# A change to a kernel

A Trainium2 kernel in Tile. Each change is traced through the code before it is run; then its result is given, and at the end why.

## The inputs

From the reference program:

~~~python
D_MODEL = 1024
BATCH = 1
SEQ = 256
DEPTH = 2
HEAD_DIM = 64
N_MIXERS = 2
MOBA_HEADS = 16
MOBA_BLOCK = 256
MOBA_TOPK = 3
MOBA_Q_CHUNK = 32
DIL_GROUPS = ((128, 1), (512, 4), (2048, 16))
DIL_HEADS_PER_GROUP = 4
DIL_HEADS = DIL_HEADS_PER_GROUP * len(DIL_GROUPS)
DIL_BLOCK = 128
D_FF = 4 * D_MODEL
ROPE_THETA = 10000.0
LN_EPS = 1e-5
DEEPNORM_ALPHA = (2.0 * DEPTH) ** 0.25
DEEPNORM_BETA = (8.0 * DEPTH) ** -0.25
N_LAYERS_A = (DEPTH + N_MIXERS - 1) // N_MIXERS
N_LAYERS_B = DEPTH // N_MIXERS
kernel_name = "hybrid_moba_dilated_sqrelu_deepnorm"
_drawn_inputs = setup_inputs
def setup_inputs(seed: int = 0) -> dict:
    key = jax.random.key(seed)
    ks = jax.random.split(key, 12)
    f32 = jnp.float32
    moba_w = MOBA_HEADS * HEAD_DIM
    dil_w = DIL_HEADS * HEAD_DIM
    x = jax.random.normal(ks[0], (BATCH, SEQ, D_MODEL), f32)
    moba_w_qkv = jax.random.normal(ks[1], (N_LAYERS_A, D_MODEL, 3 * moba_w), f32) * D_MODEL ** -0.5
    moba_w_o = jax.random.normal(ks[2], (N_LAYERS_A, moba_w, D_MODEL), f32) * (moba_w ** -0.5 * DEEPNORM_BETA)
    dil_w_qkv = jax.random.normal(ks[3], (N_LAYERS_B, D_MODEL, 3 * dil_w), f32) * D_MODEL ** -0.5
    dil_w_o = jax.random.normal(ks[4], (N_LAYERS_B, dil_w, D_MODEL), f32) * (dil_w ** -0.5 * DEEPNORM_BETA)
    mlp_w_in = jax.random.normal(ks[5], (DEPTH, D_MODEL, D_FF), f32) * D_MODEL ** -0.5
    mlp_w_out = jax.random.normal(ks[6], (DEPTH, D_FF, D_MODEL), f32) * (D_FF ** -0.5 * DEEPNORM_BETA)
    ln_mix_g = 1.0 + 0.02 * jax.random.normal(ks[7], (DEPTH, D_MODEL), f32)
    ln_mix_b = 0.02 * jax.random.normal(ks[8], (DEPTH, D_MODEL), f32)
    ln_mlp_g = 1.0 + 0.02 * jax.random.normal(ks[9], (DEPTH, D_MODEL), f32)
    ln_mlp_b = 0.02 * jax.random.normal(ks[10], (DEPTH, D_MODEL), f32)
    return {"x": x, "moba_w_qkv": moba_w_qkv, "moba_w_o": moba_w_o,
            "dil_w_qkv": dil_w_qkv, "dil_w_o": dil_w_o,
            "mlp_w_in": mlp_w_in, "mlp_w_out": mlp_w_out,
            "ln_mix_g": ln_mix_g, "ln_mix_b": ln_mix_b,
            "ln_mlp_g": ln_mlp_g, "ln_mlp_b": ln_mlp_b}
def setup_inputs(seed=0):
    import zlib
    import numpy as np
    out = dict(_drawn_inputs(seed))
    spreads = {}
    factors = {}
    for name, (base, spread) in spreads.items():
        noise = np.random.default_rng([zlib.crc32(name.encode()), seed]).standard_normal(out[name].shape)
        drawn = base * np.exp(spread * noise) if base else spread * noise
        out[name] = __import__('jax').numpy.asarray(drawn.astype(out[name].dtype))
    for name, factor in factors.items():
        out[name] = (out[name] * factor).astype(out[name].dtype)
    return out
~~~

## The kernel

This version passes the check below. Parts that the changes do not touch are left out, as marked.

~~~python
from contextlib import ExitStack
import concourse.bass as bass
import concourse.tile as tile
from concourse import mybir
from concourse._compat import with_exitstack
F32 = mybir.dt.float32
F32R = mybir.dt.float32r
BF16 = mybir.dt.bfloat16
AF = mybir.ActivationFunctionType
ALU = mybir.AluOpType
P = 128
S = 256
D = 1024
KT = D // P
DFF = 4096
NH0 = 16
NH1 = 12
HD = 64
NG = 3
DEPTH = 2
ALPHA = (2.0 * DEPTH) ** 0.25
EPS = 1e-5
SCALE = HD ** -0.5
NEG = -1.0e30
HUGE = 3.0e38
NCH = DFF // 512
NX = (1, 1)
TAIL = (6, 4, 6, 6)
NHI, NLO = 10, 10
ADD_ENG = "DVE"
ORDER0 = "qk-0 qk-1 x-0 v-0 s-0 x-1 qk-2 o-0 s-1 g-0 qk-3 o-1 s-2 b-0 s-3 v-1 t-2 p-3"
HEAD1 = '00'
STEPS = (
    "f20 fd0 f21 f30 fc0 f40 f31 f41 fa0 fd1 f80 fa1 f90 A4 f50 f81 f51 Aa Ad fc1 ba f70 bd b4 A2 fb0 f91 "
    "b2 ac fe0 f71 fe1 A3 f60 bc ff0 f61 b3 ff1 Ae fb1 A6 a7 be b6 A8 o1 b7 b8 ob o0 o9 z O5 Of",
    "f20 f21 fd0 f30 fc0 f40 fd1 f41 fa0 f80 f31 f81 f50 fa1 f51 Ad f90 Aa A4 fc1 ba f70 b4 f71 bd A2 b2 "
    "f91 ac fe0 fe1 fb0 f60 A3 bc ff0 b3 ff1 f61 A5 fb1 Ae a7 b5 be A6 O9 o1 b7 Ab b6 bb z Of o0 o8",
)
BY_DMA = ({2, 6, 8, 14}, {2, 5, 6, 10, 14})
FAR = (
    {("f", 7, 0), ("f", 10, 1), ("f", 12, 0), ("f", 12, 1), ("f", 14, 1), ("o", 1, 1), ("s", 6, 0), ("s", 10, 0)},
    {("s", 2, 1), ("s", 5, 2), ("f", 2, 1), ("f", 7, 0), ("f", 11, 0), ("f", 14, 1), ("s", 10, 0), ("s", 14, 0)},
)
FAR_W = {0, 12, 14, 16, 21, 32, 34, 35, 36, 39, 43, 48, 53, 57}
GB_AT, MASK_AT = "fc1", "f21"
SQUARES = ("AAAAAAAAAAAAAAAA", "AAAAAAAAAAAAAAAA")
CAST = (frozenset({("o", 9, 0), ("s", 10, 0)}), frozenset({("o", 12, 0)}))
CAST_W = frozenset({20})
TWICE = (frozenset({2}), frozenset({6}))
def kinds_of(i):
    at = {int(x[1], 16): x[0] for x in STEPS[i].split() if x[0] in "oOaAGM"}
    return [at[p].replace("a", "s").replace("A", "S") for p in range(DFF // 256)]
ORDER1 = "qk-0 qk-1 s-0 s-1 gb-0 v-01 qk-2 p-0 v-10 v-11 s-2 p-3"
HEADS1 = (0, 4, 8, 1, 5, 9, 2, 6, 10, 3, 7, 11)
OTAGS = {"o": "acc", "p": "tp", "t": "tp"}
HOMES = (("ta", "ta"), ("pt0", "pt1"))
NTA = 5
NRAW = 7
NFIRST = 6
PER = 1024 // (NFIRST * P)
HELD, HELD_ON = 3, 2
BEHIND = {(0, 2): 64, (1, 0): 384, (1, 2): 1}
STAGE_HOME = (("raw", NRAW),) * 4 + (("g", 1), ("b", 1)) + (("tok", 2),) * 2
STAGE_PARTS = (
    ((1, 3, NFIRST), ("DVE", "ACT", "ACT"), ((0, 1, "SP"), (2, 3, "ACT"))),
    ((2, NFIRST), ("DVE", "ACT"), ((0, 1, "SP"), (2, 2, "ACT"))),
    ((2, NFIRST), ("ACT", "ACT"), ((0, 1, "SP"), (2, 2, "SP"))),
    ((NFIRST,), ("ACT",), ((0, 1, "SP"),)),
)
WARM = (512,) * 6 + (384,)
AHEAD = {'turn': (1.0, 4.0), 'head': (0.5, 0.5), 'score': (3.0, 2.5, 3.0, 3.0, 3.0, 3.0, 3.0), 'prob': (-1.0, 5.0, -1.0, -1.0, -1.0, -1.0), 'weigh': 0.0, 'square': -1.0}
BEGIN = {"SP": 0.74, "DVE": 0.86, "ACT": 0.76, "POOL": 1.2, "PE": 0.78}
LAT = 0.14
LATS = {("DVE", "DVE"): 0.12, ("DVE", "POOL"): 0.2}
PE_OUT, PE_IN = 0.25, 0.4
PE_COLD = 5.3
ISSUE, FETCH = 0.47, 1.27
BURST = 18.0
RATES = ((2.4, 380e3), (3.0, 270e3), (4.6, 235e3), (5.5, 120e3), (BURST, 390e3), (1e9, 270e3))
LANDED = (0.55, 1.6)
def latency(p, q):
    if p.eng == "SP":
        return LANDED[p.end > BURST]
    if p.eng == "PE":
        return 0.0 if q.eng == "PE" else PE_OUT
    return PE_IN if q.eng == "PE" else LATS.get((p.eng, q.eng), LAT)
def landed(o, t, bus):
    if o.eng == "POOL":
        bus = max(t + DMA_FETCH, bus) + o.xfer / 370e3
        return bus, max(bus, t + (DMA_CASTS if o.xfer % 2 else DMA_LANDS))
    t = max(t + FETCH, bus)
    t += o.xfer / next(rate for until, rate in RATES if t < until)
    return t, t
class Buf:
    def __init__(self, pool, shape, dtype, tag, name):
        self.pool, self.shape, self.dtype, self.tag, self.name = pool, shape, dtype, tag, name
        self.real = None
        self.state = {}
        self.left = 0
        self.ops = []
        self.held = False
        self.reader = None
    @property
    def t(self):
        if self.real is None:
            self.real = self.pool.tile(self.shape, self.dtype, tag=self.tag, name=self.name)
        return self.real
class Op:
    __slots__ = ("n", "eng", "cost", "fn", "preds", "succs", "bufs", "due", "wait", "ready", "end", "xfer", "early", "ahead")
class Plan:
    def __init__(self):
        self.ops = []
        self.caps = {}
        self.queue = {}
        self.first = {}
        self.reused = []
    def buf(self, pool, shape, dtype, tag, cap, name):
        b = Buf(pool, shape, dtype, tag, name)
        self.caps[tag] = cap
        q = self.queue.setdefault(tag, [])
        q.append(b)
        if tag in REUSE and len(q) > cap:
            self.reused.append((b, q[-1 - cap]))
        self.first.setdefault(tag, b)
        return b
    def op(self, eng, cost, fn, reads=(), writes=(), xfer=0.0, early=0.0, ahead=0.0):
        o = Op()
        o.n, o.eng, o.cost, o.fn, o.xfer = len(self.ops), eng, cost, fn, xfer
        o.early, o.ahead = early, ahead
        o.preds, o.succs, o.bufs = set(), [], set()
        for group, is_write in ((reads, False), (writes, True)):
            for item in group:
                b, key = item if isinstance(item, tuple) else (item, None)
                o.bufs.add(b)
                for k, st in b.state.items():
                    if key is None or k is None or k == key:
                        if st[0] is not None:
                            o.preds.add(st[0])
                        if is_write:
                            o.preds.update(st[1])
                st = b.state.setdefault(key, [None, []])
                if is_write:
                    if key is None:
                        b.state = {None: [o, []]}
                    else:
                        st[0], st[1] = o, []
                else:
                    st[1].append(o)
        o.preds.discard(o)
        for p in o.preds:
            p.succs.append(o)
        for b in o.bufs:
            b.left += 1
            b.ops.append(o)
        self.ops.append(o)
        return o
    def order(self):
        clock = {e: BEGIN[e] for e in ("PE", "SP")}
        bus = 0.0
        for o in self.ops:
            t = max([clock.get(o.eng, 0.0)] + [p.end + latency(p, o) for p in o.preds])
            o.end = t + o.cost
            if o.eng in clock:
# ... lines 164 to 168 left out
        after = {}
# ... lines 170 to 173 left out
        for o in reversed(self.ops):
            for q in after.get(o.n, ()):
                d = q.due - o.cost - latency(o, q)
                o.due = d if o.due is None else min(o.due, d)
            for q in o.succs:
                d = q.due - o.cost - latency(o, q)
                o.due = d if o.due is None else min(o.due, d)
            if o.due is None:
                o.due = t - o.early
        engines = sorted({o.eng for o in self.ops})
        free = {e: BEGIN[e] for e in engines}
        bus = 0.0
        ring = [0.0] * DMA_RING
        cand = {e: [] for e in engines}
        slots = {tag: [0.0] * cap for tag, cap in self.caps.items()}
        done = []
        for o in self.ops:
            o.wait = len(o.preds)
            o.ready = 0.0
            if not o.wait:
                cand[o.eng].append(o)
        loads = [o for o in self.ops if o.eng == "SP"]
        def start_of(o):
            s = max(o.ready, free[o.eng])
            if o.xfer and o.eng == "POOL":
                s = max(s, ring[-DMA_RING])
            need = {}
            for b in o.bufs:
                if not b.held:
                    need.setdefault(b.tag, []).append(b)
                elif b.tag in BANKS and o.eng != "PE" and b.reader and b.reader.eng != o.eng:
                    s = max(s, b.reader.end + latency(b.reader, o))
            for tag, bs in need.items():
                q = self.queue[tag]
                spare = 0
                if {id(b) for b in q[: len(bs)]} != {id(b) for b in bs}:
                    if tag not in LOOSE:
                        return None
                    spare = 1
                if len(slots[tag]) < len(bs) + spare:
                    return None
                s = max(s, sorted(slots[tag])[len(bs) - 1])
            return s
        total = len(self.ops)
        while len(done) < total:
            best = None
            for e in engines:
                lst = [(start_of(o), o) for o in cand[e] if e != "SP" or o is loads[0]]
                lst = [x for x in lst if x[0] is not None]
                if not lst:
                    continue
                first = min(s for s, _ in lst)
                s, o = min((x for x in lst if x[0] <= first), key=lambda x: (x[1].due + (x[1].cost if x[1].eng != "PE" and x[0] < BURST else 0.0), x[1].n))
                if e in PATIENT:
                    worst = PATIENT[e]
                    now, ready = s, o
                    for s2, o2 in lst:
                        if now < s2 < now + ready.cost and o2.due < ready.due:
                            waits = max(s2 - o2.due, s2 + o2.cost - ready.due)
                            runs = max(now - ready.due, now + ready.cost - o2.due)
                            if runs - waits > max(worst, IDLE * (s2 - now)):
                                worst, s, o = runs - waits, s2, o2
                if best is None or s < best[0]:
                    best = (s, o)
            assert best is not None
            s, o = best
            cand[o.eng].remove(o)
            if o.eng == "SP":
                loads.pop(0)
            for b in o.bufs:
                if not b.held:
                    slots[b.tag].remove(min(slots[b.tag]))
                    self.queue[b.tag].remove(b)
                    b.held = True
            cost = o.cost * 2 if o.eng == "PE" and s < PE_COLD else o.cost
            free[o.eng] = s + cost
            o.end = s + cost
            if o.xfer:
                bus, o.end = landed(o, s, bus)
                if o.eng == "POOL":
                    ring.append(o.end)
            done.append((s, o.n, o))
            for b in o.bufs:
                if o.eng != "PE":
                    b.reader = o
                b.left -= 1
                b.last = max(getattr(b, "last", 0.0), o.end + (PE_OUT if o.eng == "PE" else LAT))
                if not b.left:
                    slots[b.tag].append(b.last)
            for q in o.succs:
                q.wait -= 1
                q.ready = max(q.ready, o.end + latency(o, q))
                if not q.wait:
                    cand[q.eng].append(q)
        done.sort(key=lambda x: x[:2])
        return [o for _, _, o in done]
    def emit(self):
        ops = self.order()
        for tag in LAYOUT:
            self.first[tag].t
        for o in ops:
            o.fn()
LOOSE = ("tp",)
BANKS = ("tp", "acc")
REUSE = ("tp", "ta", "acc")
DMA_ISSUE, DMA_FETCH, DMA_LANDS, DMA_CASTS, DMA_RING = 1.0, 2.0, 8.4, 5.0, 6
CELLS = [("v", 4)] * 4 + [("q0hi", 1), ("q0lo", 1), ("q1hi", 1), ("q1lo", 1)] + [("sc0", 4)] * 4 + [("sc1", 4)] * 4 + [
    ("pt0", 2), ("pt1", 2)] * 2
BIG = [("ahi", 3), ("alo", 3)] * 2
LAYOUT = (
    "bst mx sm mv rstd ta raw whi wlo g b xs0 xs1 tok m1 ahi alo ropet q0hi q0lo q1hi q1lo v sc1 sc0 pt0 pt1 ident"
).split()
LAST_SPANS = (
    ("POOL", 0, 128, (0,), "ACT"), ("DVE", 128, 384, (0,), "SP"), ("DVE", 512, 384, (1, 2), "SP"),
    ("DVE", 896, 128, (2,), "ACT"),
)
PATIENT = {'DVE': 0.1, 'ACT': 0.1}
IDLE = 0.6
@with_exitstack
def tile_trunk(
    ctx: ExitStack,
    tc: tile.TileContext,
    x: bass.AP,
    xw0: bass.AP,
    wqk0: bass.AP,
    wv0: bass.AP,
    wo0: bass.AP,
    wqk1: bass.AP,
    wv1a: bass.AP,
    wv1b: bass.AP,
    wo1: bass.AP,
    win: bass.AP,
    wout: bass.AP,
    lng: bass.AP,
    lnb: bass.AP,
    rope0: bass.AP,
# ... lines 310 to 314 left out
):
# ... lines 316 to 319 left out
    sb = ctx.enter_context(tc.tile_pool(name="sb", bufs=1))
    ps_pool = ctx.enter_context(tc.tile_pool(name="ps", bufs=1, space=bass.MemoryType.PSUM))
    class Bufs:
        def __init__(self, pl, bufs):
            self.pl, self.bufs = pl, bufs
        def tile(self, shape, dtype, tag, name):
            return self.pl.tile(shape, dtype, tag=tag, name=name, bufs=self.bufs)
    def mk(shape, dt, tag, bufs, space=None):
        uid[0] += 1
        return plan.buf(Bufs(space or sb, bufs), shape, dt, tag, bufs, f"{tag}_{uid[0]}")
    def psum(tag):
        return mk([P, 512], F32, tag, 4, ps_pool)
    def f32(ap):
        return ap.bitcast(F32)
    def act(n, aps=0, sbuf=False):
        return n / 1200 + (0.093 if sbuf else 0.055) + 0.093 * aps
    def dve(n, aps=0, fast=False):
        return n / (1920 if fast else 960) + 0.07 + 0.06 * aps
    def dma(dst, src, reads=(), writes=(), nbytes=0, eng="SP"):
        queue = nc.sync if eng == "SP" else nc.scalar
        op(eng, ISSUE, lambda: queue.dma_start(dst(), src), reads, writes, xfer=nbytes)
    def split(n, src, hi, lo, r, whi, wlo, sbuf=False, hi_eng="ACT"):
        if hi_eng == "ACT":
            op("ACT", act(n, sbuf=sbuf), lambda: nc.scalar.activation(hi(), src(), AF.Copy), r, whi)
        else:
            op("DVE", dve(n), lambda: nc.vector.tensor_copy(hi(), src()), r, whi)
        op(
            "DVE", dve(n),
            lambda: nc.vector.tensor_tensor(lo(), src(), f32(hi()), op=ALU.subtract), list(r) + list(whi), wlo,
        )
    def mm(out_ap, lhsT, rhs, start, stop):
        nc.tensor.matmul(out_ap, lhsT, rhs, start=start, stop=stop)
    class W:
        pass
    def cast_in(hi, src):
        op("POOL", DMA_ISSUE, lambda: nc.gpsimd.dma_start(hi.t, src), (), [(hi, 0)], xfer=P * 1024 * 4 - 1)
    def add_in(lo, hi, src, keys=()):
        op("ACT", act(1024, sbuf=True), lambda: nc.scalar.activation(lo.t, f32(hi.t), AF.Copy, scale=-1.0), [(hi, 0)], [(lo, 0)])
        op("POOL", DMA_ISSUE, lambda: nc.gpsimd.dma_start(lo.t, src(), accum_op=ALU.add), keys, [(lo, 0)], xfer=P * 1024 * 8)
    def load_far(src):
        w = W()
        w.hi = mk([P, 1024], F32R, "whi", NHI)
        w.lo = mk([P, 1024], F32R, "wlo", NLO)
        cast_in(w.hi, src)
        add_in(w.lo, w.hi, lambda: src)
        return w
    loads = [0]
    def load_w(src):
        loads[0] += 1
        return load_as(src, loads[0] - 1 in FAR_W, loads[0] - 1 in CAST_W)
    def load_near(src, cast=False):
        w = W()
        w.raw = mk([P, 1024], F32, "raw", NRAW)
        w.hi = mk([P, 1024], F32R, "whi", NHI)
        w.lo = mk([P, 1024], F32R, "wlo", NLO)
        dma(lambda: w.raw.t, src, (), [(w.raw, 0)], P * 1024 * 4)
        if cast:
            cast_in(w.hi, src)
            low_part(w.raw, w.hi, w.lo, [(w.raw, 0)])
        else:
            split(1024, lambda: w.raw.t, lambda: w.hi.t, lambda: w.lo.t, [(w.raw, 0)], [(w.hi, 0)], [(w.lo, 0)], sbuf=True)
        return w
    def load_as(src, far, cast):
        return load_far(src) if far else load_near(src, cast)
    def low_part(raw, hi, lo, keys):
        tt(1024, lambda: lo.t, lambda: raw.t, lambda: f32(hi.t), ALU.subtract, [*keys, (hi, 0)], [(lo, 0)])
    xs = [mk([P, 4, 2, S], F32R, f"xs{i}", 1) for i in range(2)]
    class Stage:
        def __init__(self, kt, hi, lo):
            self.kt, self.hi, self.lo = kt, hi, lo
            self.raw = mk([P, D], F32, *STAGE_HOME[kt])
            ends, self.engines, loads = STAGE_PARTS[min(kt, len(STAGE_PARTS) - 1)]
            cuts = [S] + [S + n * P for n in ends]
            self.parts = list(zip([0] + cuts[:-1], cuts))
            if kt == HELD:
                raw, c = stages[0].raw, stages[0].parts[HELD_ON][0]
                op("POOL", 0.1, lambda: nc.gpsimd.tensor_copy(self.raw.t[:, 0:1], raw.t[:, c : c + 1]), [(raw, HELD_ON)], [(self.raw, 0)])
            for first, last, eng in loads:
                if (kt, first) in BEHIND:
                    n = BEHIND[kt, first]
                    c = slice(self.parts[first][0], self.parts[first][0] + n)
                    op("DVE", dve(n), lambda c=c: nc.vector.memset(self.raw.t[:, c], 0.0), (), [(self.raw, first)])
                self.load(self.parts[first][0], self.parts[last][1], tuple(range(first, last + 1)), eng)
            a, k = kt // 4, kt % 4
            keys = [(kt, m) for m in range(2)]
            split(
                S, lambda: self.raw.t[:, :S], lambda: xs[a].t[:, k, 0, :], lambda: xs[a].t[:, k, 1, :],
                [(self.raw, 0)], [(xs[a], (0, *m)) for m in keys], [(xs[a], (1, *m)) for m in keys], sbuf=True,
            )
            for i, (c0, c1) in list(enumerate(self.parts))[1:]:
                src = slice(c0, c1)
                dst = slice(self.col(0) + c0 - S, self.col(0) + c1 - S)
                split(
                    c1 - c0, lambda src=src: self.raw.t[:, src], lambda dst=dst: hi.t[:, dst],
                    lambda dst=dst: lo.t[:, dst], [(self.raw, i)], [(hi, (kt, i))], [(lo, (kt, i))], sbuf=True,
                    hi_eng=self.engines[i - 1],
                )
        def load(self, c0, c1, keys, eng):
            c = slice(c0, c1)
            dma(
                lambda: self.raw.t[:, c], xw0[self.kt][:, c], (), [(self.raw, i) for i in keys],
                P * (c1 - c0) * 4, eng,
            )
        def col(self, j):
            return self.kt % PER * NFIRST * P + j * P
        def part(self, j):
            return next(i for i, (c0, c1) in enumerate(self.parts) if c0 <= S + j * P < c1)
        def mms(self, ps, j, term):
            kt, hi, lo = self.kt, self.hi, self.lo
            c = slice(self.col(j), self.col(j) + P)
            w, p = ((hi, 0), (hi, 1), (lo, 0))[term]
            start, stop = kt == term == j % 2 == 0, kt == KT - 1 and term == 2 and j % 2 == 1
            op(
                "PE", 0.12,
                lambda: mm(
                    ps.t[:, j % 2 * S : j % 2 * S + S], w.t[:, c], xs[kt // 4].t[:, kt % 4, p, :], start, stop
                ),
                [(w, (kt, self.part(j)))] + [(xs[kt // 4], (p, kt, m)) for m in range(2)], [ps],
            )
    def const(src, shape, nm):
        t = mk(shape, F32, nm, 1)
        n = 4
        for d in shape:
            n *= d
        dma(lambda: t.t, src, (), [t], n)
        return t
    expo = mk([P, 1], F32, "expo", 1)
# ... lines 447 to 454 left out
    def idle(n, reads=()):
        ones = nc.const_aps.tensor
        op(
            "PE", n / 2400, lambda: mm(idle_ps.t[:, :n], ones(1.0, [P, P], BF16), ones(1.0, [P, n], BF16), True, True),
            list(reads), [idle_ps],
        )
# ... lines 461 to 463 left out
    for kt in range(KT):
        if kt % PER == 0:
            pair = [mk([P, 1024], F32R, t, n) for t, n in (("whi", NHI), ("wlo", NLO))]
        stages.append(Stage(kt, *pair))
    ropes = [const(rope0, [P, 2, S], "ropet")]
    xtok = []
    late = {}
    def load_x(m):
        t = mk([P, D], F32, "tok", 2)
        dma(lambda: t.t, x[m * P : (m + 1) * P, :], (), [t], P * D * 4)
        xtok.append(t)
    def load_row(i, src, tag):
        t = mk([P, D], F32, tag, 1)
        dma(lambda: t.t, src[i].partition_broadcast(P), (), [t], P * D * 4 * 1.6)
        return t
    def load_gb(i):
        return load_row(i, lng, "g"), load_row(i, lnb, "b")
    def xk(kt, ms):
        return [(xs[kt // 4], (part, kt, m)) for part in range(2) for m in ms]
    def mm_wstat_wide(tiles):
        def go_hi(ps, w, kt):
            both = xs[kt // 4].t[:, kt % 4, :, :].rearrange("p h s -> p (h s)")
            mm(ps.t, w.hi.t[:, kt * P : (kt + 1) * P], both, kt == 0, False)
        def go_lo(ps, w, kt):
            mm(ps.t[:, S:], w.lo.t[:, kt * P : (kt + 1) * P], xs[kt // 4].t[:, kt % 4, 0, :], False, kt == KT - 1)
        for ps, w in tiles:
            for kt in range(KT):
                op("PE", 0.2275, lambda a=(ps, w, kt): go_hi(*a), [(w.hi, 0)] + xk(kt, (0, 1)), [ps])
        for ps, w in tiles:
            for kt in range(KT):
                op("PE", 0.12, lambda a=(ps, w, kt): go_lo(*a), [(w.lo, 0)] + xk(kt, (0, 1)), [ps])
    def mm_xstat(ps, ws, m, n, late, ahead=0.0):
        t = slice(m * P, (m + 1) * P)
        per = 1024 // n
        def go(kt, terms, first, last):
            w = ws[kt // per]
            c = slice((kt % per) * n, (kt % per + 1) * n)
            for i, (x_part, w_part) in enumerate(terms):
                mm(
                    ps.t[:, :n], xs[kt // 4].t[:, kt % 4, x_part, t], (w.hi, w.lo)[w_part].t[:, c],
                    first and kt + i == 0, last and kt == KT - 1,
                )
        third = (1, 0) if late == "x" else (0, 1)
        for terms, first, last in ((((0, 0), third[::-1]), True, False), ((third,), False, True)):
            for kt in range(KT):
                w = ws[kt // per]
                op(
                    "PE", len(terms) * (n / 2400 + 0.0135),
                    lambda kt=kt, terms=terms, first=first, last=last: go(kt, terms, first, last),
                    [((w.hi, w.lo)[i], 0) for i in {t[1] for t in terms}]
# ... lines 514 to 516 left out
    def part(t, c0, n):
        return lambda: t.t[:, c0 : c0 + n]
    class Cells:
        def __init__(self):
            self.small = list(CELLS)
            self.big = list(BIG)
            self.half = []
            self.gone = set()
        def take(self, dtype, wide=False):
            if wide and not self.half and self.big:
                tag = self.big.pop(0)
                b = mk([P, 1024], F32R, *tag)
                self.half = [(b, 0, tag), (b, 512, None)]
            if wide and self.half:
                b, c0, tag = self.half.pop(0)
                return b, c0, c0 // 512
            if self.small:
                tag = self.small.pop(0)
                return mk([P, 512], dtype, *tag), 0, 0
            raise ValueError("cells")
        def spot(self, tag):
            if tag in self.gone:
                raise ValueError(tag)
            b = mk([P, 1024], F32R, tag, 1)
            return [(b, 0, 0), (b, 512, 1)]
        def give(self, cells):
            for b, c0, _ in cells:
                if b.tag in ("g", "b", "m1"):
                    continue
                if (b.tag, 3) in BIG:
                    if c0:
                        self.big.append((b.tag, 3))
                else:
                    self.small.append(next(x for x in CELLS if x[0] == b.tag))
    def blocks(hi, lo, n):
        (h, hc, hk), (l, lc, lk) = hi, lo
        return [
            (part(h, hc + i * P, P), part(l, lc + i * P, P), [(h, hk), (l, lk)])
            for i in range(n)
        ]
    def split_to(src, hi, lo, n):
        (t, c0, keys), (h, hc, hk), (l, lc, lk) = src, hi, lo
        split(n, part(t, c0, n), part(h, hc, n), part(l, lc, n), [(t, k) for k in keys], [(h, hk)], [(l, lk)], sbuf=True)
    def spare():
        return mk([P, 512], F32R, "ta", NTA), 0, 0
    def duo_sums(u, cells):
        t, c0, k0 = u
        k1 = k0 + 1
        s = mk([P, 512], F32, "ta", NTA)
        a11, a21, a12, a22 = [part(t, c0 + i * P, P) for i in range(4)]
        s3, r2, s4 = [part(s, i * P, P) for i in range(3)]
# ... lines 568 to 576 left out
        return b11, b12, b22, q1, q2, q3, q4
    def load_duo(pair, single, by_dma, far, cast):
        x, y = [mk([P, 1024], F32, "raw", NRAW) for _ in range(2)]
        hi, lo, q = single
        xk, yk = [(x, 0), (x, 1)], [(y, 0), (y, 1)]
        x0, x1, y0, y1 = part(x, 0, 512), part(x, 512, 512), part(y, 0, 512), part(y, 512, 512)
        dma(lambda: x.t, pair[:, :1024], (), xk, P * 1024 * 4)
        dma(lambda: y.t, pair[:, 1024:], (), yk, P * 1024 * 4)
        def wide(t, part, src, again):
            h, l = [mk([P, 1024], F32R, tag, n) for tag, n in (("whi", NHI), ("wlo", NLO))]
            keys = [(t, 0), (t, 1)]
            if part in cast:
                cast_in(h, src)
            else:
                op("ACT", act(1024, sbuf=True), lambda: nc.scalar.activation(h.t, t.t, AF.Copy), keys, [(h, 0)])
            if part in far:
                add_in(l, h, again, [] if src is not None else keys)
            else:
                low_part(t, h, l, keys)
            return [(h, l, c, 0) for c in (0, 512)]
        split(512, x0, part(hi, q * 512, 512), part(lo, q * 512, 512), xk[:1], [(hi, q)], [(lo, q)], sbuf=True)
        w3, w2 = wide(y, 0, pair[:, 1024:], lambda: pair[:, 1024:])
        if by_dma:
            op(
                "POOL", DMA_ISSUE, lambda: nc.gpsimd.dma_start(x.t, pair[:, 512:1536], accum_op=ALU.add), xk, xk,
                xfer=P * 1024 * 8,
            )
# ... lines 604 to 608 left out
        if by_dma > 1:
            op(
                "POOL", DMA_ISSUE, lambda: nc.gpsimd.dma_start(y1(), pair[:, :512], accum_op=ALU.add), yk[1:], yk[1:],
                xfer=P * 512 * 8,
            )
            op("POOL", DMA_ISSUE, lambda: nc.gpsimd.dma_start(y.t, x.t, accum_op=ALU.add), xk + yk, yk, xfer=P * 1024 * 8)
        else:
            tt(512, y0, y0, x0, ALU.add, yk[:1] + xk[:1], yk[:1])
# ... lines 617 to 619 left out
    def mm_duo(bank, a, w, first, last):
        ah, al, ak = a
        wh, wl, wc, wk = w
        def go():
            for i, (x, y) in enumerate(((ah, wh), (ah, wl), (al, wh))):
                mm(bank.t, x(), y.t[:, wc : wc + 512], first and i == 0, last and i == 2)
        op("PE", 3 * (512 / 2400 + 0.0135), go, ak + [(wh, wk), (wl, wk)], [bank])
    def rows_of(ahi, alo, j):
        def get(m):
            t = slice(m * P, (m + 1) * P)
            return (lambda: ahi.t[:, j, t]), (lambda: alo.t[:, j, t]), [(ahi, (j, m)), (alo, (j, m))]
        return get
    def mm_rows(pieces, item, m, behind=()):
# ... lines 633 to 635 left out
        def go():
            a, b = ah(), al()
            for acc, c0, n, begin in pieces:
                mm(acc.t[:, :n], a, w.hi.t[:, c0 : c0 + n], pos == begin, False)
                mm(acc.t[:, :n], a, w.lo.t[:, c0 : c0 + n], False, False)
            for acc, c0, n, _ in pieces:
                mm(acc.t[:, :n], b, w.hi.t[:, c0 : c0 + n], False, last)
        op(
            "PE", 3 * sum(p[2] / 2400 + 0.0135 for p in pieces), go,
            [(w.hi, 0), (w.lo, 0), *ak, *behind], [p[0] for p in pieces],
        )
    def tt(n, out_ap, a, b, alu, r, w, eng="DVE", extra=0.0):
        if eng == "DVE":
            op("DVE", dve(n) + extra, lambda: nc.vector.tensor_tensor(out_ap(), a(), b(), op=alu), r, w)
        else:
            op("POOL", n / 480 + 0.17, lambda: nc.gpsimd.tensor_tensor(out_ap(), a(), b(), op=alu), r, w)
    def stt(n, aps, dst, a, s, b, o0, o1, r, w):
        op(
            "DVE", dve(n, aps),
            lambda: nc.vector.scalar_tensor_tensor(dst(), a(), s(), b(), op0=o0, op1=o1), r, w,
        )
    def rotate(xy, ropet):
        def pair(ap):
            return ap.rearrange("p (i s) -> p i s", i=2)
        def table(i):
            return ropet.t[:, i, :].unsqueeze(1).to_broadcast([P, 2, S])
        prods = []
        for half, ps in enumerate(xy):
            ps = ps()
            b, a = mk([P, 512], F32, "ta", NTA), mk([P, 512], F32, "ta", NTA)
            src = ps
            if isinstance(ps, list):
                for i, bank in enumerate(ps):
                    c = slice(i * S, i * S + S)
                    op("ACT", act(S), lambda c=c, b=b, bank=bank: nc.scalar.activation(b.t[:, c], bank.t[:, S:], AF.Copy),
                       [bank], [(b, i)])
                    tt(S, lambda c=c, b=b: b.t[:, c], lambda bank=bank: bank.t[:, :S], lambda c=c, b=b: b.t[:, c], ALU.add,
# ... lines 673 to 680 left out
        for i, (a, b, alu) in enumerate(((xc, ys, ALU.subtract), (yc, xs_, ALU.add))):
            tt(512, lambda a=a: a.t, lambda a=a: a.t, lambda b=b: b.t, alu, [a, b], [a])
            hi, lo = mk([P, 512], F32R, f"q{i}hi", 1), mk([P, 512], F32R, f"q{i}lo", 1)
            split(512, lambda a=a: a.t, lambda hi=hi: hi.t, lambda lo=lo: lo.t, [a], [hi], [lo], sbuf=True)
            out.append((hi, lo))
        return out
    def proj_wide(ws):
        tiles = [(psum("acc"), w) for w in ws]
        mm_wstat_wide(tiles)
        return [ps for ps, _ in tiles]
    first_ps = [psum("acc") for _ in range(NFIRST // 2)]
    for st in stages:
        todo = sorted((st.kt + j > 0, term, j) for term in range(3) for j in range(NFIRST))
        for _, term, j in todo:
            st.mms(first_ps[j // 2], j, term)
# ... lines 696 to 723 left out
        def __init__(self, cost, go, reads, writes, after):
            self.cost, self.go, self.reads, self.writes, self.after = cost, go, reads, writes, after
        def with_(self, other):
            def go():
                self.go()
                other.go()
            def after():
                self.after()
                other.after()
            return Visit(self.cost + other.cost, go, self.reads + other.reads, self.writes + other.writes, after)
        def alone(self):
            op("PE", self.cost + 0.3, self.go, self.reads, self.writes, ahead=AHEAD["weigh"])
            self.after()
    def mask_min(n, dst, src, mask, init, accum, r, w):
        op(
            "DVE", n / 960 + 0.076,
            lambda: nc.vector.tensor_tensor_reduce(
                out=dst(), in0=src(), in1=mask(), scale=-SCALE, scalar=init(), op0=ALU.add, op1=ALU.min,
                accum_out=accum(),
            ),
            r, w,
        )
    def exps(n, e, bias, total, r, w):
        op(
            "ACT", act(n, 2, True),
            lambda: nc.scalar.activation(e(), e(), AF.Exp, bias=bias(), scale=-1.0, accum_out=total()), r, w,
        )
    def recip(sm):
        op("DVE", 0.08, lambda: nc.vector.reciprocal(sm.t, sm.t), [sm], [sm])
    def scale_by(n, e, s, r, w):
        op("DVE", dve(n, 1, True), lambda: nc.vector.tensor_scalar(e(), e(), s(), None, op0=ALU.mult), r, w)
    def transposes(ps, pairs, r, ahead=None):
        ident = late["ident"]
        def go():
            for c, src in pairs:
                nc.tensor.transpose(ps.t[:, c : c + P], src(), ident.t)
        op("PE", 0.109 * len(pairs), go, list(r) + [ident], [ps], ahead=AHEAD["prob"][turns["prob"]] if ahead is None else ahead)
    halves = (slice(0, P), slice(P, S))
    def copy_out(n, ps, tag):
        t = mk([P, 512], F32, tag, NTA if tag == "ta" else 2)
        op("ACT", act(n), lambda: nc.scalar.activation(t.t[:, :n], ps.t[:, :n], AF.Copy), [ps], [t])
        return t
    def weigh(o, v, vc, pt, n, c0, start, stop):
        for h in range(2):
            c = slice(vc + 64 * h, vc + 64 * h + 64)
            mm(o.t[64 * h : 64 * h + 64, c0 : c0 + n], v.t[:, c], pt(h), start, stop)
    def attn_out(o, c0, ahi, alo, j, src, key=None):
        keys = [(j, 0), (j, 1)]
        c = slice(c0, c0 + S)
        view = (lambda ap: ap.rearrange("p (a b c) -> p a b c", a=4, b=4)) if src else (lambda ap: ap)
        split(
            S, (lambda: o.t[:, c].rearrange("p (c b a) -> p a b c", a=4, b=4)) if src else (lambda: o.t[:, c]),
            lambda: view(ahi.t[:, j, :]), lambda: view(alo.t[:, j, :]), [(o, key)],
            [(ahi, k) for k in keys], [(alo, k) for k in keys],
        )
# ... lines 779 to 795 left out
        def go():
            for i, c in enumerate(cols):
                weigh(o, v[0], c, lambda h: pt0[i].t[:, h * S : (h + 1) * S], S, i * S, True, False)
                weigh(o, v[1], c, lambda h: pt1.t[:, (2 * i + h) * P : (2 * i + h + 1) * P], P, i * S + P, False, True)
        def after():
            for i, j in enumerate(js):
                attn_out(o, i * S, ahi, alo, j, True)
# ... lines 803 to 807 left out
        for kb in range(2):
# ... lines 809 to 823 left out
        def part(gi):
            v, vc = vs[gi]
            if gi == 0:
                for kb in range(2):
                    weigh(o[0], v[kb], vc, lambda h: pts[kb].t[:, h * S : (h + 1) * S], S, 0, kb == 0, kb == 1)
            else:
                for m in range(2):
                    weigh(
                        o[gi // 2], v[m], vc, lambda h: pts[gi + 1].t[:, h * S + m * P : h * S + (m + 1) * P], P,
                        gi % 2 * S + m * P, True, True,
                    )
        def go():
            for gi in range(NG):
                part(gi)
        def after():
            for gi in range(NG):
                attn_out(o[gi // 2], gi % 2 * S, ahi, alo, gi, False)
        turns["prob"] += 1
        return Visit(1.72, go, [t for v, _ in vs for t in v] + pts, o, after)
    def evac_v(ps, n):
        v = mk([P, 512], F32, "v", 4)
        op("ACT", act(n), lambda: nc.scalar.activation(v.t[:, :n], ps.t[:, :n], AF.Copy), [ps], [v])
        return v
    def act_tiles():
        return mk([P, 4, S], F32R, "ahi", 3), mk([P, 4, S], F32R, "alo", 3)
    def ln_stats(st, ns, guarded=False):
        mv = mk([P, 2], F32, "mv", 3)
        rs = mk([P, 2], F32, "rstd", 3)
# ... lines 852 to 861 left out
    def guard(st, i):
        op("DVE", 0.07, lambda: nc.vector.tensor_scalar(st.t[:, i, 2:3], st.t[:, i, 2:3], D * EPS, None, op0=ALU.add),
           [(st, i)], [(st, i)])
    def store(z, m, c, key, early, eng="SP"):
        queue = nc.sync if eng == "SP" else nc.scalar
        op(eng, ISSUE, lambda: queue.dma_start(out[m * P : (m + 1) * P, c], z.t[:, c]), [(z, key)], (), early=early)
# ... lines 868 to 929 left out
    def new_acc():
        return [[(psum("acc"), n * 512, 512, 0) for n in range(2)] for _ in range(2)]
# ... lines 932 to 962 left out
    def half_sum(ps, i, u):
        t, c0, _ = u
        c = part(t, c0 + i * S, S)
        op("ACT", act(S), lambda: nc.scalar.activation(c(), ps.t[:, S:], AF.Copy), [ps], [(t, i)])
        tt(S, c, lambda: ps.t[:, :S], c, ALU.add, [ps, (t, i)], [(t, i)])
    def square(u, eng):
        t, c0, _ = u
        both = [(t, 0), (t, 1)]
        c = part(t, c0, 512)
        if eng == "A":
            op("ACT", act(512, 0, True), lambda: nc.scalar.activation(c(), c(), AF.Relu), both, both)
            op("ACT", act(512, 0, True), lambda: nc.scalar.activation(c(), c(), AF.Square), both, both)
        else:
            stt(512, 0, c, c, lambda: 0.0, c, ALU.max, ALU.mult, both, both)
# ... lines 977 to 996 left out
        def __init__(self, i, last):
            self.i, self.last = i, last
            self.nx = NX[i]
        def head(self):
            i, nx = self.i, self.nx
            self.ws = [[load_w(win[i][c * 4 + j]) for j in range(4)] for c in range(nx)]
            whole = kinds_of(i)[0] in "sS"
            self.chunks = {c: (mk([P, 1024], F32, "ahi", 3), None) if whole else act_tiles() for c in range(nx)}
            self.half(0)
        def half(self, m):
            ps = [psum("tp") for _ in range(self.nx)]
            for c in range(self.nx):
                mm_xstat(ps[c], self.ws[c], m, 512, "x", AHEAD["head"][m])
            for c in range(self.nx):
                relu_sq_tok(ps[c], m, *self.chunks[c])
# ... lines 1012 to 1027 left out
            def bank(m, n, first):
                if acc[m][n] is None:
                    acc[m][n] = (psum("acc"), n * 512, 512, 0 if first else -1)
                return acc[m][n][0]
            def ready(p):
                u, homes = held[p]
                kind = kinds[p]
                if kind in "oO":
                    hi, lo = homes if kind == "O" else (spare(), spare())
                    split_to((*u[:2], (0, 1)), hi, lo, 512)
                    h, l = blocks(hi, lo, 4), None
                    held[p] = [lambda m, k=k: h[2 * k + m] for k in range(2)]
                else:
                    held[p] = duo_sums(u, homes)
            def load(src, key):
                return load_as(src, key in FAR[i], key in CAST[i])
# ... lines 1044 to 1061 left out
            def do_pair(p):
                if kinds[p] in "os" and p in held:
                    ready(p)
                if p < 2 * nx and kinds[p] == "o":
                    gets = [rows_of(*chunks[p // 2], p % 2 * 2 + k) for k in range(2)]
                else:
                    gets = held[p]
                    cells.give(taken[p])
                return gets
            def do_out(p, late):
                for m in range(2):
                    for n in range(2):
                        bank(m, n, True)
                for k, get in enumerate(do_pair(p)):
                    item = (get, load(wout[i][p][:, k * 1024 : k * 1024 + 1024], ("o", p, k)), items[0], total)
                    items[0] += 1
                    if late:
                        tail.append(item)
                    else:
                        for m in range(2):
                            mm_rows(acc[m], item, m)
# ... lines 1083 to 1096 left out
                def prod(t, a, w):
                    begun[t] += 1
                    mm_duo(prods[t], a, w, begun[t] == 1, begun[t] == nduo)
                def go(m, n, a, w):
                    new = acc[m][n] is None
                    mm_duo(bank(m, n, False), a, w, new, False)
# ... lines 1103 to 1158 left out
    def layer0(between):
        attn = [act_tiles() for _ in range(2)]
        V = [None, None]
        def do_v(n):
            ws = [load_w(wv0[n * 4 + j]) for j in range(4)]
            if n == 0:
                late["m0"] = m0 = mk([P, 2, 512], F32, "m1", 1)
                dma(lambda: m0.t[:, 0, :S], mask0, (), [m0], P * S * 4)
                late["ident"] = const(ident_in, [P, P], "ident")
            V[n] = []
            for m in range(2):
                ps = psum("tp" if n == m == 0 else "acc")
                mm_xstat(ps, ws, m, 512, "w")
                V[n].append(evac_v(ps, 512))
# ... lines 1173 to 1175 left out
            def mask(c):
                return m0.t[:, 0, c]
# ... lines 1178 to 1207 left out
        def project(g):
            def half(i):
                j = 4 * g + 2 * i
                if j < NFIRST:
                    return lambda: first_ps[j // 2]
                return lambda: proj_wide([load_w(wqk0[j + t - NFIRST]) for t in range(2)])
            return rotate([half(0), half(1)], ropes[0])
# ... lines 1215 to 1245 left out
    def v1(i, m):
        if wv[i] is None:
            tiles = (wv1a, wv1b)[i]
            wv[i] = [load_w(tiles[j]) for j in range(tiles.shape[0])]
        ps = psum("acc")
        mm_xstat(ps, wv[i], m, v_cols[i], "x")
        V1[i][m] = evac_v(ps, v_cols[i])
    def layer1_head():
        for step in HEAD1.split():
            v1(int(step[0]), int(step[1]))
# ... lines 1256 to 1338 left out
def _token_order():
    import numpy as np
    return np.arange(S).reshape(16, 4, 4).transpose(2, 1, 0).reshape(S)
# ... lines 1342 to 1348 left out
    def quads(q, k, heads):
        n = len(heads) // 4
        t = [x.reshape(D, -1, HD)[:, heads].reshape(D, n, 4, 2, 32).transpose(0, 1, 3, 2, 4) for x in (q, k)]
        t = np.stack(t, axis=3)
        return t.reshape(D, 2 * n * 4 * HD)
    def col_tiles(w):
        n = w.shape[1] // P
        return w.reshape(KT, P, n, P).transpose(2, 1, 0, 3).reshape(n, P, KT * P)
    def wide_tiles(w, n):
        c = w.shape[1] // n
        return w.reshape(4, 2, P, c, n).transpose(3, 0, 2, 1, 4).reshape(c * 4, P, 2 * n)
# ... lines 1360 to 1410 left out
_INS = ["x", "xw0", "wqk0", "wv0", "wo0", "wqk1", "wv1a", "wv1b", "wo1", "win", "wout", "lng", "lnb", "rope0", "rope1", "mask0",
        "mask1", "ident"]
def kernel(**inputs):
# ... lines 1414 to 1421 left out
    for name in _INS:
        v = _np.ascontiguousarray(data[name])
        arrays[f"in_{name}_dram"] = v
        args.append(
            nc.dram_tensor(f"in_{name}_dram", v.shape, _mybir.dt.from_np(v.dtype), kind="ExternalInput").ap()
        )
    o = nc.dram_tensor("out_0_dram", (S, D), _mybir.dt.float32, kind="ExternalOutput").ap()
# ... lines 1429 to 1435 left out
~~~

## The check

Each version is built for the chip and then run in the instruction-level simulator with its race detector on. The run must end, and the outputs must be finite and agree with the reference within bounds. A version can fail by a data race, a semaphore race, a deadlock, NaN or inf, wrong values, a read of memory that it has not written, or a refusal by the build. The simulator fills memory that was never written with NaN and refuses most reads of bytes that still belong to an earlier tile. Tile gives a tile its slot at its first write; tiles of one tag take their slots in the order in which the code first writes them, while other ready work may be reordered; a deadlock over slots is found when the kernel is built. The race detector takes semaphore waits and drains, with what follows from them, as order. Queue order serves between TensorE's matmuls and transposes, except in the row-tile case below; on another engine it does not order a compute instruction's write after an earlier compute instruction's read, whatever the distance. It also counts as data races, when nothing orders them, two engines on one PSUM bank and 32-partition quadrant, reads included; two matmuls from different row tiles of one tiling mode into one bank and quadrant; and two Pool instructions in which different Q7 cores both read or both write the same 16 partitions, the cores being counted from each operand's start partition. A wait on an engine's compute instruction covers its earlier compute instructions. Most reads of SBUF or PSUM bytes last written under another tensor's name are refused, padding included.

## Change 1, to the kernel above

~~~diff
--- before.py
+++ after.py
@@ -31,22 +31,17 @@
 ORDER0 = "qk-0 qk-1 x-0 v-0 s-0 x-1 qk-2 o-0 s-1 g-0 qk-3 o-1 s-2 b-0 s-3 v-1 t-2 p-3"
 HEAD1 = '00'
 STEPS = (
-    "f20 fd0 f21 f30 fc0 f40 f31 f41 fa0 fd1 f80 fa1 f90 A4 f50 f81 f51 Aa Ad fc1 ba f70 bd b4 A2 fb0 f91 "
-    "b2 ac fe0 f71 fe1 A3 f60 bc ff0 f61 b3 ff1 Ae fb1 A6 a7 be b6 A8 o1 b7 b8 ob o0 o9 z O5 Of",
-    "f20 f21 fd0 f30 fc0 f40 fd1 f41 fa0 f80 f31 f81 f50 fa1 f51 Ad f90 Aa A4 fc1 ba f70 b4 f71 bd A2 b2 "
-    "f91 ac fe0 fe1 fb0 f60 A3 bc ff0 b3 ff1 f61 A5 fb1 Ae a7 b5 be A6 O9 o1 b7 Ab b6 bb z Of o0 o8",
-)
-BY_DMA = ({2, 6, 8, 14}, {2, 5, 6, 10, 14})
-FAR = (
-    {("f", 7, 0), ("f", 10, 1), ("f", 12, 0), ("f", 12, 1), ("f", 14, 1), ("o", 1, 1), ("s", 6, 0), ("s", 10, 0)},
-    {("s", 2, 1), ("s", 5, 2), ("f", 2, 1), ("f", 7, 0), ("f", 11, 0), ("f", 14, 1), ("s", 10, 0), ("s", 14, 0)},
-)
-FAR_W = {0, 12, 14, 16, 21, 32, 34, 35, 36, 39, 43, 48, 53, 57}
-GB_AT, MASK_AT = "fc1", "f21"
-SQUARES = ("AAAAAAAAAAAAAAAA", "AAAAAAAAAAAAAAAA")
-CAST = (frozenset({("o", 9, 0), ("s", 10, 0)}), frozenset({("o", 12, 0)}))
-CAST_W = frozenset({20})
-TWICE = (frozenset({2}), frozenset({6}))
+    "f20 f21 f30 f31 f40 f41 f50 f51 f60 f61 f70 f71 a2 f80 b2 f81 a3 f90 b3 f91 a4 fa0 b4 fa1 a5 fb0 b5 fb1 "
+    "a6 fc0 b6 fc1 a7 fd0 b7 fd1 a8 fe0 b8 fe1 a9 ff0 b9 ff1 o0 aa ba ab bb ac bc od o1 z oe of",
+) * 2
+BY_DMA = (frozenset(),) * 2
+TWICE = (frozenset(),) * 2
+FAR = (frozenset(),) * 2
+FAR_W = frozenset()
+CAST = (frozenset(),) * 2
+CAST_W = frozenset()
+GB_AT = MASK_AT = "f40"
+SQUARES = ("A" * 16,) * 2
 def kinds_of(i):
     at = {int(x[1], 16): x[0] for x in STEPS[i].split() if x[0] in "oOaAGM"}
     return [at[p].replace("a", "s").replace("A", "S") for p in range(DFF // 256)]
@@ -54,7 +49,7 @@
 HEADS1 = (0, 4, 8, 1, 5, 9, 2, 6, 10, 3, 7, 11)
 OTAGS = {"o": "acc", "p": "tp", "t": "tp"}
 HOMES = (("ta", "ta"), ("pt0", "pt1"))
-NTA = 5
+NTA = 6
 NRAW = 7
 NFIRST = 6
 PER = 1024 // (NFIRST * P)
@@ -276,7 +271,7 @@
 LOOSE = ("tp",)
 BANKS = ("tp", "acc")
 REUSE = ("tp", "ta", "acc")
-DMA_ISSUE, DMA_FETCH, DMA_LANDS, DMA_CASTS, DMA_RING = 1.0, 2.0, 8.4, 5.0, 6
+DMA_ISSUE, DMA_FETCH, DMA_LANDS, DMA_CASTS, DMA_RING = 1.0, 2.0, 8.8, 7.0, 6
 CELLS = [("v", 4)] * 4 + [("q0hi", 1), ("q0lo", 1), ("q1hi", 1), ("q1lo", 1)] + [("sc0", 4)] * 4 + [("sc1", 4)] * 4 + [
     ("pt0", 2), ("pt1", 2)] * 2
 BIG = [("ahi", 3), ("alo", 3)] * 2
@@ -356,31 +351,27 @@
     def add_in(lo, hi, src, keys=()):
         op("ACT", act(1024, sbuf=True), lambda: nc.scalar.activation(lo.t, f32(hi.t), AF.Copy, scale=-1.0), [(hi, 0)], [(lo, 0)])
         op("POOL", DMA_ISSUE, lambda: nc.gpsimd.dma_start(lo.t, src(), accum_op=ALU.add), keys, [(lo, 0)], xfer=P * 1024 * 8)
-    def load_far(src):
-        w = W()
-        w.hi = mk([P, 1024], F32R, "whi", NHI)
-        w.lo = mk([P, 1024], F32R, "wlo", NLO)
-        cast_in(w.hi, src)
-        add_in(w.lo, w.hi, lambda: src)
-        return w
     loads = [0]
     def load_w(src):
         loads[0] += 1
         return load_as(src, loads[0] - 1 in FAR_W, loads[0] - 1 in CAST_W)
-    def load_near(src, cast=False):
+    def load_as(src, far, cast):
         w = W()
-        w.raw = mk([P, 1024], F32, "raw", NRAW)
+        if not (far and cast):
+            w.raw = mk([P, 1024], F32, "raw", NRAW)
         w.hi = mk([P, 1024], F32R, "whi", NHI)
         w.lo = mk([P, 1024], F32R, "wlo", NLO)
-        dma(lambda: w.raw.t, src, (), [(w.raw, 0)], P * 1024 * 4)
+        if not (far and cast):
+            dma(lambda: w.raw.t, src, (), [(w.raw, 0)], P * 1024 * 4)
         if cast:
             cast_in(w.hi, src)
+        else:
+            op("ACT", act(1024, sbuf=True), lambda: nc.scalar.activation(w.hi.t, w.raw.t, AF.Copy), [(w.raw, 0)], [(w.hi, 0)])
+        if far:
+            add_in(w.lo, w.hi, lambda: src)
+        else:
             low_part(w.raw, w.hi, w.lo, [(w.raw, 0)])
-        else:
-            split(1024, lambda: w.raw.t, lambda: w.hi.t, lambda: w.lo.t, [(w.raw, 0)], [(w.hi, 0)], [(w.lo, 0)], sbuf=True)
         return w
-    def load_as(src, far, cast):
-        return load_far(src) if far else load_near(src, cast)
     def low_part(raw, hi, lo, keys):
         tt(1024, lambda: lo.t, lambda: raw.t, lambda: f32(hi.t), ALU.subtract, [*keys, (hi, 0)], [(lo, 0)])
     xs = [mk([P, 4, 2, S], F32R, f"xs{i}", 1) for i in range(2)]
~~~

### Trace

**Step 1. Hunks in order.**
- `STEPS` becomes one string used for both layers. This changes the order of MLP steps `f`, `a`, `b`, `o`, `z`, and through it `raw`, `whi`, `wlo`, `ta`, the cells, and PSUM tags `tp` and `acc`.
- `BY_DMA`, `TWICE`, `FAR`, `FAR_W`, `CAST` and `CAST_W` become empty. The Pool-queue cast and accumulate DMAs that they select disappear.
- `GB_AT = MASK_AT = "f40"` moves the loads into `g`, `b` and perhaps `m1`.
- `SQUARES` keeps its value.
- `NTA` goes from 5 to 6, so tag `ta` grows by one `[P, 512]` fp32 slot.
- `DMA_LANDS` and `DMA_CASTS` change. They are numbers in the planner's time model.
- `load_far` and `load_near` merge into `load_as`, touching `raw`, `whi` and `wlo`.

**Step 2. Does the new string name every pair once?**
`kinds_of` collects tokens whose first letter is in `"oOaAGM"`. The tokens are a2 to a9, aa, ab, ac (pairs 2 to 12), and o0, o1, od, oe, of (0, 1, 13, 14, 15). That is 11 + 5 = 16 pairs, so `at[p]` finds every p. The `f` tokens run f20, f21 to ff0, ff1: 14 pairs with two halves, 28 tokens. Each a-pair has its b token after it: a2…b2, a9…b9, aa ba, ab bb, ac bc. Every `a` or `o` of a pair above 1 follows both of its f halves; a9 comes after f91, and od after fd1. `f40` occurs, so the loads keyed on it fire. The bookkeeping closes.

**Step 3. Does the number of duos break `prod`'s stop flag?**
`mm_duo(prods[t], a, w, begun[t] == 1, begun[t] == nduo)` needs nduo to match. Old layer 0 had duos 4, a, d, 2, c, 3, e, 6, 7, 8 = 10. Old layer 1 had d, a, 4, 2, c, 3, 5, e, 7, 6, b = 11. The new plan has 11 in both, a count that layer 1 already ran. The seen lines start each product at its first duo and stop it at the nduo-th. How nduo is computed is left out.

**Step 4. Who starts the accumulators?**
In `go`, `new = acc[m][n] is None`, and the first duo writes with `first` true. a2 now leads, and o0 comes only after b9. In `do_out`, `bank(m, n, True)` therefore finds a bank that exists if `go` has visited all four; its stored begin is -1, so `pos == begin` is false and the matmul accumulates. If one bank were still None, begin is 0, which matches `pos` for the first item. `items[0]` starts with o0, which covers that case too. Neither case clears a live sum.

**Step 5. `load_as` with far = cast = False.**
First trip, `load_w` number 0: `0 in FAR_W` and `0 in CAST_W` are both false. `w.raw`, `w.hi` and `w.lo` are made; `dma` writes `(w.raw, 0)`; ACT executes `nc.scalar.activation(w.hi.t, w.raw.t, AF.Copy)` with read `(w.raw, 0)` and write `(w.hi, 0)`; `low_part` subtracts on DVE, reading `[*keys, (hi, 0)]` and writing `(lo, 0)`. The removed `split` issued exactly these two computations with the same operands, engines and keys. A middle trip, number 20, once cast by Pool, now takes the ACT copy. The last trips 53 and 57, once far, do the same. `raw` is written by the DMA before either read, and all three operands lie in SBUF. `tt` is a local name defined lower down, but `load_as` is first called from the layers, after it exists.

**Step 6. Do emptied sets reach a path never built?**
`load_duo` with `by_dma` 0 takes `tt(512, y0, y0, x0, ALU.add, …)`. Old layer 0 already took it for duos 3, 4, 7, a, c and d, none of them in `BY_DMA[0]`. In `wide`, `part in cast` false gives the ACT copy and `part in far` false gives `low_part`; both were used for most parts. The removed accumulates had been ordered through the keys of `x`, `y` and `lo`; nothing remains that needed those waits. Lines 604 to 608 and 617 to 619 are left out.

**Step 7. Cells.**
`CELLS` gives 4 + 4 + 4 + 4 + 4 = 20 cells, and `BIG` four tiles, or 8 halves. The old layer 0 string had pairs 2, 3, 4, 5, 8, 9, a, c, d opened or in work by the time of `ba`, nine at once. The new string has 2 to 7 before a2, then f80 before b2: seven. The middle trip (a5 fb0 b5 fb1) again has seven. After ff1 six remain, a to f, and the number falls. The lower-case kinds get `ready` at `do_pair`, as ac and a7 did. Exactly how many cells each takes is left out, but the demand by pairs falls from nine to seven, so `raise ValueError("cells")` looks less close than before. No G or M token and no `spot` need appears in the string.

**Step 8. Slots of `ta`.**
oe and of are lower-case and late: `spare(), spare()` gives each two `ta` slots, which the tail holds until its rows run. That is four of six, leaving two. The old layer 1 had only o8 of that sort: two of five, leaving three. Could the end of the layer need three at once? `ln_half`, `out_and_ln` and `combine` are left out, so this cannot be settled. `z` precedes oe in the string, so combine's `ta` tiles are queued ahead of them. od holds two earlier and frees them with its matmuls. The added slot fits this pattern, but leaves a real residue of doubt: a shortage would end in `assert best is not None` at build time.

**Step 9. g, b and the mask at f40.**
`load_row` makes `g` and `b` of cap 1. Their earlier tenants include Stage rows 4 and 5 and the mixer's norm rows, all coded earlier. SP loads go in code order, so a load waiting on the mixer norm delays later weights. Its reader precedes the MLP's own input `xs`, and needs no later load visible here. Deadlock does not follow.

**Step 10. Space, in bytes per partition.**
raw 28672, whi 40960, wlo 40960, g and b 8192, xs 16384, tok 8192, m1 4096, ahi and alo 24576, ropet 2048, q 8192, v 8192, sc 16384, pt 8192, ident 512: 215552. With `ta` at 10240 this is 225792 before; at 12288 it is 227840 after. The Trainium skill's SBUF page gives 229376 active and about 208 KiB once the descriptor scratch is taken. The passing version already exceeds that second figure, so the scratch must be set smaller somewhere in the omitted lines. 1536 bytes remain for bst, mx, sm, mv, rstd, expo and scratch. mv and rstd at cap 3 are tens of bytes each and expo is one `[P, 1]` tile; the others are not shown. This is tight and not decided by a printed line.

**Step 11. Values and races.**
Layer 0 has one more duo than before and layer 1 the same number, with unchanged hi/lo arithmetic. Dependences come from Tile for every tile; fewer Pool instructions remain, and no new engine meets a bank.

**Step 12. Weighing.**
The riskiest new demand is the sixth `ta` slot together with oe and of holding four. The space sum stays below 229376, and z is coded ahead of both pairs. No printed line gives a failure. The forecast is a pass; a refusal over space, then a slot deadlock at build, are the likeliest alternatives.

Verdict before the run: it passes the check (chance of passing: 67 in 100).

### Result

The version was refused by the build.

~~~text
ValueError: Not enough space for pool "sb" with 223.3125 kb per partition, max_allocated=0 in MemoryType.SB. There was 221.8740234375 kb per partition left
  Pool allocated at kernel.py:315
  line 1421, in kernel: tile_trunk(tc, *args, o)
~~~

## Trying a fix

The message says that pool "sb" asks for 223.3125 kb, or 228672 bytes, per partition, while 221.8740234375 kb, or 227199 bytes, is left: 1473 bytes too many. Step 10's printed tiles come to 227840 bytes, so the small remaining ones add 832, and its count leaves open whether that fits. The size of a tag is its bufs times its largest tile, padded to a multiple of 32 bytes per partition. `NTA = 6` gives tag `ta` six `[P, 512]` fp32 tiles, 12288 bytes, against 10240 with five. No other changed line adds an SBUF slot or widens a tile. A repair has to free at least 1473 bytes. Setting `NTA` back to 5 frees 2048 and leaves `STEPS`, the emptied sets and the merged `load_as` alone; `NRAW` at 6 would also do, but takes a slot from a tag that the change did not enlarge.

~~~diff
--- before.py
+++ after.py
@@ -50,5 +50,5 @@
 OTAGS = {"o": "acc", "p": "tp", "t": "tp"}
 HOMES = (("ta", "ta"), ("pt0", "pt1"))
-NTA = 6
+NTA = 5
 NRAW = 7
 NFIRST = 6
~~~

The pool falls to 226624 bytes, 575 below the 227199 left, so the refusal goes. The new risk is tag `ta`: late `oe` and `of` hold four of five slots until their rows run, which leaves one. Slots go in code order, so a deadlock needs those rows to wait for two later `ta` tiles at once; the left-out tail likely has no such wait. The order and values have not been checked by a run yet, which keeps some doubt. Chance of passing: 80 in 100.

The patched version passed the check.

The run confirms that five `ta` slots fit and that the new step order builds and gives right values with them; the patched version was not run on a chip. The patch cures the fault and gives up only the change's sixth `ta` slot. `NRAW` at 6 would free 4096 bytes and keep that slot, but no run tested it. The forecast's "the left-out tail likely has no such wait" was a guess at left-out lines; the pass shows only that no deadlock arose.

## Why change 1 failed

A tag reserves its cap times its largest padded tile, whatever the steps use: `mk` passes the cap on as `bufs`, and the pool takes all of it at once. The limit that decides is the space that the build reports as left, which is below the 224 KiB of active memory that the Trainium skill's SBUF page gives. With five `ta` slots the first kernel stayed under that limit, by about half a KiB.

On a chip. The build refuses this version, so no program exists and nothing reaches a chip.

The trace in hindsight. Step 10 stopped short at its close. Its sum is right, but it measured it against 229376, the whole active memory, and left "1536 bytes remain for bst, mx, sm, mv, rstd, expo and scratch". Step 12 repeated the ceiling: "The space sum stays below 229376". That sum omitted the small tiles and any reserve, so being below the ceiling proved nothing.

The printed code showed that `LAYOUT` names five more tags that must be paid for, besides `expo`, and that the change adds 2048 bytes to a pool whose printed tiles already came within 3584 bytes of the physical end. Step 10 saw that the 208 KiB figure could not hold here and called the space tight, and Step 12 named a refusal over space as the likeliest alternative, yet the forecast was still a pass.

Step 8 treated the sixth slot as relief for its doubt about a `ta` shortage; the slot was the fault. The patched version passes with five slots, so the new step order did not need the sixth.

To carry over. When a change adds a slot or a tag, or widens a tag's largest tile, in a pool near the end of SBUF, add up cap times the bytes of the largest tile, padded to a multiple of 32 bytes per partition, for every tag, small ones included, and compare with the space left after the builder's reserve, not with the 224 KiB of active memory.
